# A change to a kernel

A Trainium2 kernel in Tile. Each change is traced through the code before it is run; then its result is given, and at the end why.

## The inputs

From the reference program:

~~~python
D_MODEL = 1024
BATCH = 1
SEQ = 512
DEPTH = 1
HEAD_DIM = 64
N_SB = 4
N_MOBA = 4
N_FOX = 4
N_DSA = 4
BRANCH_W = 4 * HEAD_DIM
N_BRANCH = 4
Q_BLOCK = 128
MOBA_BLOCK = 256
MOBA_TOPK = 3
MOBA_Q_CHUNK = 32
DSA_TOPK = 256
IDX_HEADS = 8
IDX_DIM = 32
T5_BUCKETS = 32
T5_MAX_DIST = 128
D_FF = 2816
CONV_W = 3
RMS_EPS = 1e-6
NEG_BIG = -1e30
IN_SIZES = (
    [BRANCH_W] * 3
    + [BRANCH_W] * 3
    + [BRANCH_W] * 3 + [N_FOX]
    + [BRANCH_W, HEAD_DIM, HEAD_DIM]
    + [IDX_HEADS * IDX_DIM, IDX_DIM, IDX_HEADS]
)
P_IN = int(sum(IN_SIZES))
IN_SPLITS = tuple(int(v) for v in np.cumsum(IN_SIZES)[:-1])
DEPTH_2 = 2
MIX_WIDTH = D_MODEL
N_GROUPS = 4
GROUP_WIDTH = MIX_WIDTH // N_GROUPS
EPS = 1e-6
ROPE_THETA = 10000.0
MLA_HEADS = 4
MLA_NOPE = 64
MLA_ROPE = 32
MLA_V = GROUP_WIDTH // MLA_HEADS
MLA_Q_LORA = 256
MLA_KV_LORA = 128
ATTN_BLOCK = 128
SG_HEADS = 4
SG_CHUNK = 128
SG_HALF = GROUP_WIDTH
HG_HEADS = 4
HG_KEY = 128
HG_VAL = GROUP_WIDTH // HG_HEADS
RET_QK = 64
def setup_inputs(seed=0):
    out = dict(first_inputs(seed))
    for name, value in second_inputs(seed + 1).items():
        if name != "x":
            out[name + "_2"] = value
    return out
def setup_inputs(seed=0):
    import zlib
    import numpy as np
    out = dict(_drawn_inputs(seed))
    spreads = {}
    factors = {}
    for name, (base, spread) in spreads.items():
        noise = np.random.default_rng([zlib.crc32(name.encode()), seed]).standard_normal(out[name].shape)
        drawn = base * np.exp(spread * noise) if base else spread * noise
        out[name] = __import__('jax').numpy.asarray(drawn.astype(out[name].dtype))
    for name, factor in factors.items():
        out[name] = (out[name] * factor).astype(out[name].dtype)
    return out
~~~

## The kernel

This version passes the check below. Parts that the changes do not touch are left out, as marked.

~~~python
import math
from contextlib import ExitStack, contextmanager
import numpy as np
import concourse.bass as bass
import concourse.tile as tile
from concourse import mybir
from concourse.bass import AP
F32 = mybir.dt.float32
F32R = mybir.dt.float32r
BF16 = mybir.dt.bfloat16
I32 = mybir.dt.int32
U32 = mybir.dt.uint32
AF = mybir.ActivationFunctionType
OP = mybir.AluOpType
AX = mybir.AxisListType
P = 128
T = 512
NT = 4
D = 1024
KD = 8
FF = 2816
KF = 22
NEG = -1e30
TAKEN = -3e38
def shape_constants():
# ... lines 26 to 74 left out
    for h in range(4):
        sel[h, h * 128:(h + 1) * 128] = -1
# ... lines 77 to 84 stand in the diff
class Stream:
    def __init__(self, gen, n, start, end, lane=""):
        self.gen, self.n, self.start, self.end, self.lane = gen, n, start, end, lane
# ... lines 88 to 93 stand in the diff
        nc = tc.nc
        pool = lambda **k: ctx.enter_context(tc.tile_pool(**k))
        self.cp = pool(name="cp", bufs=1)
        self.slots = {"H": 8, "X": 16, "T": 6}
        self.pools = dict.fromkeys(self.slots, pool(name="sp", bufs=1))
        self.rp = pool(name="rp", bufs=RAW)
        self.wp = pool(name="wp", bufs=SPL)
        self.tp = pool(name="tp", bufs=8)
        self.dp = pool(name="dp", bufs=1, space=bass.MemoryType.DRAM)
        self.n = 0
# ... lines 104 to 110 stand in the diff
        self.ones = cp.tile([P, 1], F32, name="ones")
        nc.vector.memset(self.ones, 1.0)
        self.mhalf = cp.tile([P, 16], F32, name="mhalf")
        nc.vector.memset(self.mhalf, -0.5)
        self.halfpi = cp.tile([P, 1], F32, name="halfpi")
        nc.vector.memset(self.halfpi, math.pi / 2)
        self.identb = cp.tile([P, P], BF16, name="identb")
        nc.vector.tensor_copy(self.identb, self.ident)
        self.identr = cp.tile([P, P], F32R, name="identr")
        nc.vector.tensor_copy(self.identr, self.ident)
    def push(self, gen, soon=False):
        w = Work(gen)
        self.queue.insert(1 if soon else len(self.queue), w)
# ... lines 124 to 155 stand in the diff
    PLACE = {"h": "H", "mix": "H", "xh": "X", "xl": "X", "mh": "X", "ml": "X", "uh": "U", "ul": "U",
             "qk": "W", "V": "W", "hq": "Q", "yh": "Y", "yl": "Y", "oh": "Y", "ol": "Y", "gate": "G"}
    SHORT = ("R", "sq", "g", "u", "hd", "cv", "rows", "out", "lv", "rst")
    def S(self, name="s", dt=F32):
        tag = self.PLACE.get(name, "T" if name in self.SHORT else "A" + self.lane)
        if tag not in self.slots:
            tag = "T"
        return self.pools[tag].tile([P, T], dt, name=self.nm(name), tag=tag, bufs=self.slots[tag])
    @contextmanager
    def phase(self, banks, **slots):
        pool = lambda **k: self.tc.tile_pool(name=self.nm("ph"), bufs=1, reuse_waits="tile", **k)
        with pool() as p, pool(space=bass.MemoryType.PSUM) as q:
            self.slots.update(slots)
            self.pools.update(dict.fromkeys(slots, p))
            self.banks, self.bank_pool = banks, q
            yield
        for t in slots:
# ... lines 173 to 184 stand in the diff
    def small(self, n, name="m"):
        return self.tp.tile([P, n], F32, name=self.nm(name), tag=f"t{n}")
    def copy(self, out, in_):
        self.flip ^= 1
        if self.flip:
            self.nc.scalar.activation(out, in_, AF.Copy)
        else:
            self.nc.vector.tensor_copy(out, in_)
    def split(self, src, hi, lo, scale=None):
        nc = self.nc
        if scale is None:
            nc.scalar.activation(hi, src, AF.Copy)
            nc.vector.tensor_tensor(lo, src, hi.bitcast(F32), op=OP.subtract)
        else:
            nc.scalar.activation(hi, src, AF.Copy, scale=scale)
            nc.vector.scalar_tensor_tensor(lo, src, scale, hi.bitcast(F32), op0=OP.mult, op1=OP.subtract)
# ... lines 201 to 206 stand in the diff
        for c0, n in segs:
            nc.sync.dma_start(rv[:, :, at:at + n],
                              W[k0 * P:(k0 + nk) * P, c0:c0 + n].rearrange("(k p) c -> p k c", p=P))
            at += n
        wh = self.wp.tile([P, 1024], F32R, name=self.nm("wh"), tag="wh")
        wl = self.wp.tile([P, 1024], F32R, name=self.nm("wl"), tag="wl")
        w = rep * ncol
        out = []
        for t in (wh, wl):
            out.append(t[:, :nk * w].rearrange("p (k c) -> p k c", k=nk))
        if rep == 1:
            self.split(raw[:, :nk * ncol], wh[:, :nk * w], wl[:, :nk * w])
        else:
# ... lines 220 to 225 stand in the diff
        step = max(1, min(K, 1024 // ncol))
        for k0 in range(0, K, step):
# ... lines 228 to 238 stand in the diff
        ps = [self.wps() for _ in range(nm)]
        for k0, nk, (h, l) in self.units(W, K, segs, rep):
            for j in range(nm):
                for k in range(nk):
# ... lines 243 to 249 stand in the diff
        shared = ncol <= 256
        if shared:
            ps = [self.wps() for _ in range(2)]
            ps = [ps[t // 2][:, (t % 2) * 256:(t % 2) * 256 + ncol] for t in range(NT)]
        else:
            ps = [self.wps()[:, :ncol] for _ in range(NT)]
        for k0, nk, (h, l) in self.units(W, K, segs):
            for t in range(NT):
                for k in range(nk):
                    s = slice(t * P, (t + 1) * P)
# ... lines 260 to 266 stand in the diff
        total = sum(ap.shape[0] for _, ap in parts)
        self.colt = self.cp.tile([P, total], F32, name="colt")
        self.col0 = {}
        at = 0
        groups = []
        for key, ap in parts:
            self.col0[key] = at
            r = 0
            while r < ap.shape[0]:
                g, o = divmod(at + r, P)
                n = min(P - o, ap.shape[0] - r)
                if g == len(groups):
                    groups.append([])
                groups[g].append((o, ap[r:r + n]))
                r += n
            at += ap.shape[0]
        for g, items in enumerate(groups):
            t = self.S("rows")
            rows = min(P, total - g * P)
# ... lines 286 to 290 left out
    def col(self, key, i=0):
        c = self.col0[key] + i
        return self.colt[:, c:c + 1]
    class Next:
        def __init__(self, net, gain, scales=(None,)):
            self.net, self.gain, self.scales = net, gain, scales
            self.hi, self.lo = [None] * KD, [None] * KD
            self.acc = [None] * len(scales)
        def add(self, k, t):
            net, nc = self.net, self.net.nc
            if self.gain is not None:
                self.hi[k], self.lo[k] = net.S("xh", F32R), net.S("xl", F32R)
                net.split(t, self.hi[k], self.lo[k], self.gain(k))
            for i, scale in enumerate(self.scales):
                sq = net.S("sq")
                if scale is None:
                    nc.scalar.activation(sq, t, AF.Square)
                else:
                    nc.scalar.activation(sq, t, AF.Square, scale=scale(k))
                if self.acc[i] is None:
# ... lines 311 to 323 stand in the diff
        nc = self.nc
        acc = None
        for t in tiles:
            sq = self.S(name)
            nc.scalar.activation(sq, t, AF.Square)
            if acc is None:
                acc = sq
            else:
                nc.vector.tensor_tensor(acc, acc, sq, op=OP.add)
        return acc
    def token_sums(self, accs):
        nc = self.nc
        p = self.ps()
        for i, acc in enumerate(accs):
            for t in range(NT):
                nc.tensor.matmul(p[:, i * NT + t:i * NT + t + 1], acc[:, t * P:(t + 1) * P], self.ones,
                                 start=True, stop=True)
        return p
    def rstd(self, p, n, width, eps=1e-6):
        nc = self.nc
        ms = self.small(n, "ms")
        nc.vector.tensor_scalar(ms, p, 1.0 / width, eps, op0=OP.mult, op1=OP.add)
        r = self.small(n, "r")
        nc.gpsimd.tensor_tensor(r, ms, self.mhalf[:, :n], op=OP.pow)
        return r
    def spread(self, r, name="R"):
        nc = self.nc
        hl = self.tp.tile([P, 4], F32R, name=self.nm("rh"), tag="rh"), self.tp.tile([P, 4], F32R, name=self.nm("rl"), tag="rl")
        self.split(r, *hl)
        p = self.ps()
        for t in range(NT):
            for i in range(2):
                nc.tensor.matmul(p[:, t * P:(t + 1) * P], hl[i][:, t:t + 1].to_broadcast([P, P]), self.identr,
                                 start=i == 0, stop=i == 1)
        R = self.S(name)
        nc.scalar.activation(R, p, AF.Copy)
        return R
    def to_ktiles(self, Y):
        nc = self.nc
        hi, lo = [], []
# ... lines 364 to 372 left out
    def load_x(self):
        nc, x = self.nc, self.a["x"]
        xin = [[self.S("xin") for _ in range(2)] for _ in range(NT)]
# ... lines 376 to 379 left out
    def enter(self, xin, key):
        nc = self.nc
        ss = self.small(8, "ss")
        for t in range(NT):
            for j in range(2):
                junk = self.S("junk")
                nc.scalar.activation(junk, xin[t][j], AF.Square, accum_out=ss[:, t * 2 + j:t * 2 + j + 1])
        s2 = self.small(4, "s2")
        v = ss.rearrange("p (t j) -> p t j", j=2)
        nc.vector.tensor_tensor(s2, v[:, :, 0], v[:, :, 1], op=OP.add)
        r = self.rstd(s2, NT, D)
        hi, lo = [], []
        self.xt = self.dp.tile([KD, P, T], F32, name="xt")
        for k in range(KD):
            p = self.ps()
            for t in range(NT):
                nc.tensor.transpose(p[:, t * P:(t + 1) * P], xin[t][k // 4][:, (k % 4) * P:(k % 4 + 1) * P], self.ident)
            a, b, c = self.S("xt"), self.S("xh", F32R), self.S("xl", F32R)
            nc.vector.tensor_copy(a, p)
            self.split(a, b, c, self.col(key, k))
# ... lines 400 to 406 stand in the diff
        nc.scalar.dma_start(tab[:32, :8], a["t5_bias"])
        th, tl = self.tp.tile([32, 8], F32R, name="tabh"), self.tp.tile([32, 8], F32R, name="tabl")
        self.split(tab[:32, :8], th, tl)
        cols = ((0, 512), (512, 128))
        oh = [self.S("oh") for _ in cols]
        ng = [self.S("ng") for _ in cols]
        ohr = []
        for i, (c0, n) in enumerate(cols):
            nc.scalar.dma_start(oh[i][:32, :n], a["buckets"][:, c0:c0 + n])
            ohr.append(self.S("ohr", F32R))
            nc.scalar.activation(ohr[i][:32, :n], oh[i][:32, :n], AF.Copy)
            nc.scalar.dma_start(ng[i][:, :n], a["future"][0:1, c0:c0 + n].to_broadcast([P, n]))
# ... lines 419 to 434 left out
    def first_consts(self):
# ... lines 436 to 444 left out
        self.causalb = self.cp.tile([P, P], BF16, name="causalb")
        self.nc.vector.tensor_copy(self.causalb, t[:, 3 * P:])
# ... lines 447 to 460 stand in the diff
        nc = self.nc
        def weights(t, h):
            n = (t + 1) * P
            p = self.ps()
            mm(h, t, p, n)
# ... lines 466 to 469 left out
            nm, sm = self.small(1, "nm"), self.small(1, "sm")
            if add is None:
# ... lines 472 to 493 left out
        for t in range(NT):
            for h in range(4):
                cur = weights(t, h)
                if last is not None:
                    values(*last)
                last = cur
                yield
        values(*last)
    def qk(self, q, k):
        def mm(h, t, p, n):
            rows = slice(64 * (h % 2), 64 * (h % 2) + 64)
# ... lines 505 to 524 stand in the diff
        def packed(s, t):
            return (t[0], t[1][:, :384], t[2][:, :256], t[1][:, 384:])[s]
        for pr in range(2):
            for hh in range(2):
                rows = slice(64 * hh, 64 * hh + 64)
                sp, wt = [None] * NT, [None] * NT
                sph, spl = [self.S("sph", F32R) for _ in range(3)], [self.S("spl", F32R) for _ in range(2)]
                spl.append(sph[2][:, 256:])
                wts = [self.S("wt") for _ in range(3)]
                for s in range(NT - 1, -1, -1):
                    n = T - s * P
                    p = self.ps()
                    nc.tensor.matmul(p[:, :n], k[pr][rows, s * P:(s + 1) * P], q[pr][rows, s * P:], start=True, stop=True)
# ... lines 538 to 572 left out
        nc.scalar.activation(e, e, AF.Exp, scale=-1.0)
# ... lines 574 to 598 left out
    def select_keys(self, iq, ik, iw, out):
        nc = self.nc
        for t in range(1, NT):
            n = (t + 1) * P
            acc = self.S("isc")
            for h in range(8):
                rows = slice(32 * (h % 4), 32 * (h % 4) + 32)
# ... lines 606 to 609 left out
                w = iw[:, t * 8 + h:t * 8 + h + 1]
                if h == 0:
                    nc.vector.tensor_scalar(acc[:, :n], e[:, :n], w, 0.0, op0=OP.mult, op1=OP.add)
                else:
                    nc.vector.scalar_tensor_tensor(acc[:, :n], e[:, :n], w, acc[:, :n], op0=OP.mult, op1=OP.add)
                yield
            nc.vector.tensor_tensor(acc[:, t * P:n], acc[:, t * P:n], self.causal, op=OP.add)
            oth = self.S("iso")
            for i in range(16):
                m8 = self.small(8, "m8")
                nc.vector.max(m8, acc[:, :n])
                nc.vector.match_replace(oth[:, :n], m8, acc[:, :n], TAKEN)
                acc, oth = oth, acc
# ... lines 623 to 637 stand in the diff
            def evac(j, p):
                m = mp * 4 + j
                if mixed[m] is None:
                    mixed[m] = self.S("mix")
                    nc.vector.scalar_tensor_tensor(mixed[m], G[m], 1.0, p, op0=OP.add, op1=OP.mult)
                else:
# ... lines 644 to 668 stand in the diff
        def ready(i, o, name):
            if keep is not None:
                keep(name, o)
# ... lines 672 to 678 stand in the diff
            o = [], []
            yield from self.stick_breaking(*qkv_sb, o)
            ready(0, o, "o_sb")
            self.t5_vectors()
            self.need(mb)
            q, k, V = qkv_mb
            z = [self.t5_tile(i) for i in range(4)]
            O = self.pair("O")
            yield from self.softmax_heads(self.qk(q, k), lambda hh, t: z[hh][:, 384 - P * t:512], value(V), O)
            ready(1, self.to_ktiles(O), "o_mb")
            self.need(fx)
            q, k, V = qkv_fx
# ... lines 691 to 724 left out
    def residual(self, W, K, xh, xl, h, factor=1.0, width=256, nxt=None):
        nc = self.nc
        for c0 in range(0, D, width):
            def evac(j, p):
                t = h[c0 // P + j]
                if factor == 1.0:
                    nc.vector.tensor_tensor(t, t, p, op=OP.add)
                else:
                    nc.vector.scalar_tensor_tensor(t, p, factor, t, op0=OP.mult, op1=OP.add)
                if nxt is not None:
                    nxt.add(c0 // P + j, t)
            yield from self.proj_a(W, K, [(c0, width)], xh, xl, evac)
# ... lines 737 to 748 stand in the diff
                def evac(j, p):
# ... lines 750 to 771 stand in the diff
        c0, c1 = self.col0["norm_final_g"], self.col0["ffn1_norm"]
        self.nc.vector.tensor_tensor(c, self.colt[:, c0:c0 + 8], self.colt[:, c1:c1 + 8], op=OP.mult)
# ... lines 774 to 796 stand in the diff
        for mp in range(11):
# ... lines 798 to 816 stand in the diff
    def layer_consts(self):
        t = self.S("layer")
# ... lines 819 to 855 left out
    def lower_bounds(self):
# ... lines 857 to 860 left out
        for l in range(2):
            self.lb.append(self.cp.tile([P, 4], F32, name=f"lb{l}"))
            self.omlb.append(self.cp.tile([P, 4], F32, name=f"omlb{l}"))
# ... lines 864 to 883 left out
    def gated_norm(self, O, gate, gain, centred):
# ... lines 885 to 888 left out
        if centred:
            mean = self.small(16, "gmean")
# ... lines 891 to 895 left out
        for t in range(NT):
            sq = self.S("osq")
            nc.gpsimd.tensor_tensor(sq[:, :256], O[t], O[t], op=OP.mult)
            nc.vector.tensor_reduce(ms[:, t * 4:t * 4 + 4], v(sq[:, :256]), axis=AX.X, op=OP.add)
        rs = self.rstd(ms, 16, 64)
        for t in range(NT):
            nc.gpsimd.tensor_tensor(gate[t], gate[t], gain, op=OP.mult)
# ... lines 903 to 918 stand in the diff
        nc.sync.dma_start(masks[:, :448], self.a["levels"])
        restart = [self.S("rst") for _ in range(2)]
        for i in range(2):
            nc.sync.dma_start(restart[i], self.a["restart"][:, i * T:(i + 1) * T])
        Of = [self.S("O") for _ in range(2)]
        O = [Of[t // 2][:, (t % 2) * 256:(t % 2 + 1) * 256] for t in range(NT)]
        for pr in range(2):
            (wf, F), (wq, Q) = env["f"][pr], env["q"][pr]
            self.need(wf, wq)
            K = []
            for j in range(2):
                h, f = pr * 2 + j, F[j]
                K.append(self.S("kk"))
# ... lines 932 to 947 left out
    def hgrn_head(self, h, kk, q, b64, b128, hv_work, Of, masks):
# ... lines 949 to 979 left out
        work, V = hv_work
# ... lines 981 to 1020 left out
    def retention(self, env, l, c):
        nc = self.nc
        (wq, q), (wk, k), (wv, V), (wg, G) = env["rq"], env["rk"], env["rv"], env["rg"]
# ... lines 1024 to 1031 left out
        for h in range(4):
            g = self.S("dec")
            nc.sync.dma_start(g, self.a["decay"][:, h * T:(h + 1) * T])
            rows = slice(64 * (h % 2), 64 * (h % 2) + 64)
# ... lines 1036 to 1055 left out
    def mla(self, env, l, c):
# ... lines 1057 to 1060 left out
        ms = self.small(8, "mms")
        nc.vector.tensor_scalar(ms[:, :4], p[:, :4], 1.0 / 256, 1e-6, op0=OP.mult, op1=OP.add)
        nc.vector.tensor_scalar(ms[:, 4:], p[:, 4:8], 1.0 / 128, 1e-6, op0=OP.mult, op1=OP.add)
        rr = self.small(8, "mr")
        nc.gpsimd.tensor_tensor(rr, ms, self.mhalf[:, :8], op=OP.pow)
        Rq, Rk = self.spread(rr[:, :4]), self.spread(rr[:, 4:])
        lh, ll = [], []
        for i in range(3):
            x, y = self.S("lh", F32R), self.S("ll", F32R)
            self.split(lat[i], x, y, self.col("mla_q_norm", 2 * l + i) if i < 2 else self.col("mla_kv_norm", l))
            lh.append(x)
            ll.append(y)
        cos, sin = self.load_rope(2), self.load_rope(3)
# ... lines 1074 to 1080 stand in the diff
            self.rotate(t, cos, sin, c["rot32"], rope)
            yield
        self.rotate(pe[0], cos, sin, c["rot32"], rope)
        wh, wl = self.wunit(a["mla_w_ukv_2"][l], 0, 1, [(0, 512)])
        V = self.pair("V")
        for h in range(4):
            p = self.ps()
            s = slice(h * P, (h + 1) * P)
            self.acc(p, wh[:, 0, s], wl[:, 0, s], lh[2], ll[2], True, True)
# ... lines 1090 to 1092 left out
            k.append(t)
# ... lines 1094 to 1100 left out
        def mm(h, t, p, n):
# ... lines 1102 to 1105 left out
    def spatial(self, env, l, c):
# ... lines 1107 to 1141 left out
        for h in range(4):
            p = self.ps()
            nc.tensor.matmul(p[:, :256], wt[h // 2][:, (h % 2) * P:(h % 2 + 1) * P], Vs[h // 2][:, (h % 2) * 256:(h % 2 + 1) * 256],
                             start=True, stop=True)
            b = self.col("sg_b_s", l * 4 + h)
# ... lines 1147 to 1149 left out
            yield
        env["yb"] = Y
    def mixer(self, h, l, norm, nxt, keep=None):
        with self.phase({"W": 2, "P1": 3, "P2": 3}, W=10, Q=8, Y=4, A1=MA, A2=MB):
            self.mixer_parts(h, l, norm, nxt, keep)
# ... lines 1155 to 1163 stand in the diff
        env["f"].append(tin(1696, name="hq"))
        env["q"].append(tin(1184, name="hq"))
        env["hg"] = rin(2208, AF.Silu)
        def more(at):
            if at == "half":
                env["rq"], env["rk"] = tin(2464, name="hq"), tin(2720, name="hq")
            elif at == "latent":
                env["rv"], env["rg"] = rin(2976, AF.Copy), rin(3232, AF.Silu)
            elif at == "all":
                env["u"], env["v"] = rin(416, AF.Gelu, name="hq"), rin(672, AF.Gelu, name="hq")
# ... lines 1174 to 1176 left out
        def part(name, y):
            y = self.to_ktiles(y)
            if keep is not None:
                keep(f"y{l}{name}", y)
            at = 256 * "abcd".index(name)
            left[0] -= 1
            self.push(self.residual(a["w_out_2"][l][at:at + 256], 2, *y, h, width=256, nxt=None if left[0] else nxt))
        def parts(*names):
            if not c:
                c.update(self.layer_consts())
            for name in names:
                yield from getattr(self, {"a": "mla", "b": "spatial", "c": "hgrn", "d": "retention"}[name])(env, l, c)
                part(name, env.pop("y" + name))
# ... lines 1190 to 1198 stand in the diff
            nc.sync.dma_start(pin[t], a["p_2"][l, 0, t * P:(t + 1) * P, :])
        ph, pl = self.to_ktiles(pin)
        for mp in range(4):
# ... lines 1202 to 1208 stand in the diff
                t = h[mp * 2 + j]
# ... lines 1210 to 1216 stand in the diff
        nc = self.nc
        if key is not None:
            r = self.rstd(self.token_sums(norm.acc)[:, :NT], NT, D)
            for k in range(KD):
                nc.scalar.activation(h[k], h[k], AF.Copy, scale=self.col(key, k))
        for t in range(NT):
            for j in range(2):
                p = self.ps()
# ... lines 1225 to 1227 left out
                if key is not None:
# ... lines 1229 to 1232 left out
    def load_columns(self):
# ... lines 1234 to 1236 left out
        self.columns([
            ("norm_mix_g", m(a["norm_mix_g"])), ("norm_ffn_g", m(a["norm_ffn_g"])), ("norm_final_g", v(a["norm_final_g"])),
# ... lines 1239 to 1244 left out
    def run(self, out):
        norm = self.next_norm("norm_ffn_g")
# ... lines 1247 to 1254 stand in the diff
        self.conv_ffn(h, norm, nxt)
        start = lambda n=nxt: self.between(h, n)
        for l in range(2):
            norm = self.next_norm("mix_norm", l)
            self.swiglu(h, start, "ffn1", l, norm)
# ... lines 1260 to 1269 stand in the diff
    "x", "norm_mix_g", "norm_ffn_g", "norm_final_g", "w_in", "fox_b_f", "t5_bias", "w_gate", "w_branch", "w_out",
    "w_up", "conv_w", "conv_b", "w_down", "p_2", "positions_2", "ffn1_norm_2", "ffn1_w_gate_2", "ffn1_w_up_2",
    "ffn1_w_down_2", "mix_norm_2", "w_in_2", "mla_q_norm_2", "mla_w_uq_2", "mla_kv_norm_2", "mla_w_ukv_2",
    "sg_ln_2", "sg_w_s_2", "sg_b_s_2", "hg_lb_logits_2", "hg_norm_2", "ret_norm_2", "w_out_2", "ffn2_norm_2",
    "ffn2_w_gate_2", "ffn2_w_up_2", "ffn2_w_down_2", "ple_norm_2", "ple_w_proj_2", "ple_w_gate_2", "final_norm_2",
]
def kernel(**inputs):
    import concourse.bacc as _bacc
    import concourse.tile as _tile
    from concourse.bass_utils import run_bass_kernel_spmd as _run
# ... lines 1280 to 1290 left out
~~~

## The check

Each version is built for the chip and then run in the instruction-level simulator with its race detector on. The run must end, and the outputs must be finite and agree with the reference within bounds. A version can fail by a data race, a semaphore race, a deadlock, NaN or inf, wrong values, a read of memory that it has not written, or a refusal by the build. The simulator fills memory that was never written with NaN and refuses most reads of bytes that still belong to an earlier tile. Tile gives a tile its slot at its first write; tiles of one tag take their slots in the order in which the code first writes them, while other ready work may be reordered; a deadlock over slots is found when the kernel is built. The race detector takes semaphore waits and drains, with what follows from them, as order. Queue order serves between TensorE's matmuls and transposes, except in the row-tile case below; on another engine it does not order a compute instruction's write after an earlier compute instruction's read, whatever the distance. It also counts as data races, when nothing orders them, two engines on one PSUM bank and 32-partition quadrant, reads included; two matmuls from different row tiles of one tiling mode into one bank and quadrant; and two Pool instructions in which different Q7 cores both read or both write the same 16 partitions, the cores being counted from each operand's start partition. A wait on an engine's compute instruction covers its earlier compute instructions. Most reads of SBUF or PSUM bytes last written under another tensor's name are refused, padding included.

## Change 1, to the kernel above

~~~diff
--- before.py
+++ after.py
@@ -77,8 +77,10 @@
     c["heads"] = sel
     return {k: np.ascontiguousarray(v.astype(f)) for k, v in c.items()}
 PASS = 0.2134 / 512
+LATE = 5.0, 10.0
 MA, MB = 15, 15
 RAW, SPL = 3, 3
+AHEAD, EVAC, BEHIND = 1000, -1000, 1000
 class Work:
     def __init__(self, gen):
         self.gen, self.done = gen, False
@@ -88,6 +90,9 @@
         self.at = 0.0
     def time(self):
         return self.start + (self.end - self.start) * self.at / self.n
+class Scale:
+    def __init__(self, R=None, r=None):
+        self.R, self.r = R, r
 class Net:
     def __init__(self, ctx, tc, a):
         self.tc, self.nc, self.a = tc, tc.nc, a
@@ -104,7 +109,12 @@
         self.flip = 0
         self.queue = []
         self.spent = 0.0
+        self.clock = 0.0
+        self.late = []
+        self.held = []
+        self.spare = []
         self.lane = ""
+        self.rank = None
         cp = self.cp
         self.ident = cp.tile([P, P], F32, name="ident")
         nc.sync.dma_start(self.ident, a["ident"])
@@ -124,32 +134,63 @@
         return w
     def step(self):
         w = self.queue[0]
+        own = self.tc.cur_priority
+        if self.rank is not None:
+            self.tc.cur_priority = self.rank
         try:
-            self.spent += next(w.gen)
+            t = next(w.gen)
+            self.spent += t
+            self.clock += t
+            self.run_late()
         except StopIteration:
             w.done = True
             self.queue.pop(0)
+        if self.rank is not None:
+            self.rank, self.tc.cur_priority = self.tc.cur_priority, own
+    def later(self, *items):
+        self.late += [(self.clock + t, f) for t, f in items]
+    def run_late(self, all=False):
+        while self.late and (all or self.clock >= self.late[0][0]):
+            self.late[0][1]()
+            self.late.pop(0)
+        if not self.late:
+            for evac, j, p in self.held:
+                evac(j, p)
+            self.held = []
+    def result(self, evac, j, p):
+        if self.late:
+            self.held.append((evac, j, p))
+        else:
+            evac(j, p)
     def need(self, *works):
         while not all(w.done for w in works):
             self.step()
+        if self.held:
+            self.run_late(True)
     def drain(self):
         while self.queue:
             self.step()
     def merge(self, streams, total, end):
         self.spent = 0.0
         live = list(streams)
+        tc = self.tc
+        for s in live:
+            s.rank = tc.cur_priority
+        self.rank = tc.cur_priority + EVAC
         while live:
             s = min(live, key=Stream.time)
             if self.queue and self.spent / total * end < s.time():
                 self.step()
                 continue
-            self.lane = s.lane
+            self.lane, tc.cur_priority = s.lane, s.rank
             try:
                 s.at += next(s.gen) or 1
             except StopIteration:
                 live.remove(s)
-            self.lane = ""
+            self.lane, s.rank = "", tc.cur_priority
         self.drain()
+        tc.cur_priority = max([self.rank] + [s.rank for s in streams])
+        self.rank = None
     def nm(self, s):
         self.n += 1
         return f"{s}{self.n}"
@@ -173,12 +214,12 @@
             del self.slots[t], self.pools[t]
     def bank(self, tag, name):
         if tag not in self.banks:
-            tag = "P" if tag[0] == "P" and "P" in self.banks else "W"
+            tag = next(t for t in ("P", "P2", "W") if t in self.banks)
         return self.bank_pool.tile([P, T], F32, name=self.nm(name), tag="b" + tag, bufs=self.banks[tag])
     def ps(self):
         return self.bank("P" + self.lane, "p")
     def wps(self):
-        return self.bank("W", "w")
+        return self.bank(self.spare.pop(0) if self.spare else "W", "w")
     def pair(self, name):
         t = [self.S(name) for _ in range(2)]
         return [t[i // 2][:, (i % 2) * 256:(i % 2 + 1) * 256] for i in range(4)]
@@ -201,6 +242,9 @@
     def wunit(self, W, k0, nk, segs, rep=1):
         nc = self.nc
         ncol = sum(n for _, n in segs)
+        own = self.tc.cur_priority
+        if self.rank is not None:
+            self.tc.cur_priority -= AHEAD
         raw = self.rp.tile([P, 1024], F32, name=self.nm("raw"), tag="raw")
         rv = raw[:, :nk * ncol].rearrange("p (k c) -> p k c", k=nk)
         at = 0
@@ -220,6 +264,7 @@
             v = [t[:, :nk * w].rearrange("p (k r c) -> p k r c", k=nk, r=rep) for t in (wh, wl)]
             for r in range(rep):
                 self.split(rv, v[0][:, :, r], v[1][:, :, r])
+        self.tc.cur_priority = own + 3
         return out
     def units(self, W, K, segs, rep=1):
         ncol = sum(n for _, n in segs) * rep
@@ -228,11 +273,15 @@
             nk = min(step, K - k0)
             yield k0, nk, self.wunit(W, k0, nk, segs, rep)
     def acc(self, out, wh, wl, xh, xl, first, last, swap=False, shared=False):
-        mm = self.nc.tensor.matmul
+        mm, tc = self.nc.tensor.matmul, self.tc
+        own = tc.cur_priority
+        if self.rank is not None:
+            tc.cur_priority += BEHIND
         prod = ((wh, xl), (wl, xh), (wh, xh))
         for i, (w, x) in enumerate(prod):
             l, r = (x, w) if swap else (w, x)
             mm(out, l, r, start=first and i == 0, stop=last and i == 2, skip_group_check=shared)
+        tc.cur_priority = own + 3
     def proj_a(self, W, K, segs, xh, xl, evac, rep=1, m=P):
         ncol = sum(n for _, n in segs) * rep
         nm = ncol // m
@@ -243,7 +292,7 @@
                     self.acc(ps[j][:m], h[:, k, j * m:(j + 1) * m], l[:, k, j * m:(j + 1) * m],
                              xh[k0 + k], xl[k0 + k], k0 + k == 0, k0 + k == K - 1)
                 if k0 + nk == K:
-                    evac(j, ps[j])
+                    self.result(evac, j, ps[j])
                 yield nk * 3 * T * PASS
     def proj_b(self, W, K, segs, xh, xl, evac):
         ncol = sum(n for _, n in segs)
@@ -260,7 +309,7 @@
                     self.acc(ps[t], h[:, k], l[:, k], xh[k0 + k][:, s], xl[k0 + k][:, s],
                              k0 + k == 0 and (not shared or t % 2 == 0), k0 + k == K - 1, swap=True, shared=shared)
                 if k0 + nk == K:
-                    evac(t, ps[t])
+                    self.result(evac, t, ps[t])
                 yield nk * 3 * ncol * PASS
     def columns(self, parts):
         nc = self.nc
@@ -311,13 +360,14 @@
                     self.acc[i] = sq
                 else:
                     nc.vector.tensor_tensor(self.acc[i], self.acc[i], sq, op=OP.add)
-        def finish(self):
+        def start(self):
             net = self.net
-            r = net.rstd(net.token_sums(self.acc)[:, :NT], NT, D)
-            return self.hi, self.lo, r, net.spread(r)
-        def ready(self):
-            hi, lo, _, R = self.finish()
-            return hi, lo, R
+            def rows():
+                self.r = net.rstd(net.token_sums(self.acc)[:, :NT], NT, D)
+            def tile():
+                self.R = net.spread(self.r)
+            net.later((LATE[0], rows), (LATE[1], tile))
+            return self
     def next_norm(self, key, l=0):
         return self.Next(self, lambda k: self.col(key, 8 * l + k))
     def sumsq(self, tiles, name="sq"):
@@ -400,7 +450,12 @@
             nc.scalar.dma_start(self.xt[k], a)
             hi.append(b)
             lo.append(c)
-        return hi, lo, r, self.spread(r)
+        x = Scale(r=r)
+        x.hi, x.lo = hi, lo
+        def tile():
+            x.R = self.spread(r)
+        self.later((LATE[0], tile))
+        return x
     def t5_vectors(self):
         nc, a = self.nc, self.a
         tab = self.S("tab")
@@ -447,14 +502,14 @@
         self.causal = t[:, 3 * P:]
         self.onesq = self.cp.tile([P, P], F32, name="onesq")
         self.nc.vector.memset(self.onesq, 1.0)
-    def to_tiles(self, R, scale, out, m=P, name="qk"):
+    def to_tiles(self, x, scale, out, m=P, name="qk"):
         nc = self.nc
         def evac(j, p):
             t = self.S(name)
             if scale == 1.0:
-                nc.vector.tensor_tensor(t[:m], p[:m], R[:m], op=OP.mult)
+                nc.vector.tensor_tensor(t[:m], p[:m], x.R[:m], op=OP.mult)
             else:
-                nc.vector.scalar_tensor_tensor(t[:m], p[:m], scale, R[:m], op0=OP.mult, op1=OP.mult)
+                nc.vector.scalar_tensor_tensor(t[:m], p[:m], scale, x.R[:m], op0=OP.mult, op1=OP.mult)
             out.append(t)
         return evac
     def softmax_heads(self, mm, add, V, O, masked=False):
@@ -505,20 +560,20 @@
             self.nc.tensor.matmul(p[:, :n], q[h // 2][rows, t * P:(t + 1) * P], k[h // 2][rows, :n],
                                   start=True, stop=True)
         return mm
-    def heads_in(self, W, c0, xh, xl, r, R, extra=0):
+    def heads_in(self, W, c0, x, extra=0):
         nc = self.nc
         q, k, V = [], [], []
         ex = self.small(NT * extra, "ex") if extra else None
         def evac(t, p):
             if t == 0:
                 V.extend(self.pair("V"))
-            nc.scalar.activation(V[t], p[:, :256], AF.Copy, scale=r[:, t:t + 1])
+            nc.scalar.activation(V[t], p[:, :256], AF.Copy, scale=x.r[:, t:t + 1])
             if extra:
-                nc.vector.tensor_scalar_mul(ex[:, t * extra:(t + 1) * extra], p[:, 256:256 + extra], r[:, t:t + 1])
+                nc.vector.tensor_scalar_mul(ex[:, t * extra:(t + 1) * extra], p[:, 256:256 + extra], x.r[:, t:t + 1])
         def work():
-            yield from self.proj_a(W, KD, [(c0, 256)], xh, xl, self.to_tiles(R, 0.125, q))
-            yield from self.proj_a(W, KD, [(c0 + 256, 256)], xh, xl, self.to_tiles(R, 1.0, k))
-            yield from self.proj_b(W, KD, [(c0 + 512, 256 + extra)], xh, xl, evac)
+            yield from self.proj_a(W, KD, [(c0, 256)], x.hi, x.lo, self.to_tiles(x, 0.125, q))
+            yield from self.proj_a(W, KD, [(c0 + 256, 256)], x.hi, x.lo, self.to_tiles(x, 1.0, k))
+            yield from self.proj_b(W, KD, [(c0 + 512, 256 + extra)], x.hi, x.lo, evac)
         return self.push(work()), q, k, V, ex
     def stick_breaking(self, q, k, V, o):
         nc = self.nc
@@ -623,15 +678,15 @@
                 yield
             nc.vector.tensor_scalar(oth[:, :n], acc[:, :n], -2e38, NEG, op0=OP.is_gt, op1=OP.mult)
             out[t] = oth
-    def gate(self, i, xh, xl, R, G):
+    def gate(self, i, x, G):
         nc, W = self.nc, self.a["w_gate"][0, i]
         for mp in range(4):
             def evac(j, p):
                 t = self.S("gate")
-                nc.vector.tensor_tensor(t, p, R, op=OP.mult)
+                nc.vector.tensor_tensor(t, p, x.R, op=OP.mult)
                 nc.scalar.activation(t, t, AF.Tanh, scale=0.5)
                 G.append(t)
-            yield from self.proj_a(W, KD, [(mp * 256, 256)], xh, xl, evac)
+            yield from self.proj_a(W, KD, [(mp * 256, 256)], x.hi, x.lo, evac)
     def branch(self, i, G, o, mixed):
         nc, W = self.nc, self.a["w_branch"][0, i]
         for mp in range(2):
@@ -644,25 +699,25 @@
                     nc.vector.scalar_tensor_tensor(G[m], G[m], 1.0, p, op0=OP.add, op1=OP.mult)
                     nc.gpsimd.tensor_tensor(mixed[m], mixed[m], G[m], op=OP.add)
             yield from self.proj_a(W, 2, [(mp * 512, 512)], *o, evac)
-    def first_mixer(self, xh, xl, r, R, nxt, keep=None):
+    def first_mixer(self, x, nxt, keep=None):
         nc, a = self.nc, self.a
         W = a["w_in"][0]
         iq, ik, dq, dk = [], [], [], []
         iw = self.small(32, "iw")
         dv = self.S("dv")
         def evac_v(t, p):
-            nc.scalar.activation(dv[:, t * 64:(t + 1) * 64], p[:, :64], AF.Copy, scale=r[:, t:t + 1])
-            nc.vector.tensor_scalar_mul(iw[:, t * 8:(t + 1) * 8], p[:, 64:72], r[:, t:t + 1])
-        self.push(self.proj_a(W, KD, [(2948, 32)], xh, xl, self.to_tiles(R, 1.0, ik), rep=4))
-        self.push(self.proj_a(W, KD, [(2692, 256)], xh, xl, self.to_tiles(R, 1.0, iq)))
-        index = self.push(self.proj_b(W, KD, [(2628, 64), (2980, 8)], xh, xl, evac_v))
-        sb, *qkv_sb, _ = self.heads_in(W, 0, xh, xl, r, R)
-        mb, *qkv_mb, _ = self.heads_in(W, 768, xh, xl, r, R)
+            nc.scalar.activation(dv[:, t * 64:(t + 1) * 64], p[:, :64], AF.Copy, scale=x.r[:, t:t + 1])
+            nc.vector.tensor_scalar_mul(iw[:, t * 8:(t + 1) * 8], p[:, 64:72], x.r[:, t:t + 1])
+        self.push(self.proj_a(W, KD, [(2948, 32)], x.hi, x.lo, self.to_tiles(x, 1.0, ik), rep=4))
+        self.push(self.proj_a(W, KD, [(2692, 256)], x.hi, x.lo, self.to_tiles(x, 1.0, iq)))
+        index = self.push(self.proj_b(W, KD, [(2628, 64), (2980, 8)], x.hi, x.lo, evac_v))
+        sb, *qkv_sb, _ = self.heads_in(W, 0, x)
+        mb, *qkv_mb, _ = self.heads_in(W, 768, x)
         G = [[] for _ in range(4)]
-        gates = [self.push(self.gate(0, xh, xl, R, G[0]))]
-        fx, *qkv_fx, f = self.heads_in(W, 1536, xh, xl, r, R, extra=4)
-        self.push(self.proj_a(W, KD, [(2308, 256)], xh, xl, self.to_tiles(R, 0.125, dq)))
-        ds = self.push(self.proj_a(W, KD, [(2564, 64)], xh, xl, self.to_tiles(R, 1.0, dk), rep=2))
+        gates = [self.push(self.gate(0, x, G[0]))]
+        fx, *qkv_fx, f = self.heads_in(W, 1536, x, extra=4)
+        self.push(self.proj_a(W, KD, [(2308, 256)], x.hi, x.lo, self.to_tiles(x, 0.125, dq)))
+        ds = self.push(self.proj_a(W, KD, [(2564, 64)], x.hi, x.lo, self.to_tiles(x, 1.0, dk), rep=2))
         self.first_consts()
         mixed = [None] * KD
         value = lambda V: lambda hh, s: V[s][:, hh * 64:hh * 64 + 64]
@@ -672,7 +727,7 @@
             self.need(gates[i])
             self.push(self.branch(i, G[i], o, mixed), soon=True)
             if i < 3:
-                gates.append(self.push(self.gate(i + 1, xh, xl, R, G[i + 1])))
+                gates.append(self.push(self.gate(i + 1, x, G[i + 1])))
         sel = [None] * NT
         def attention():
             self.need(sb)
@@ -737,12 +792,11 @@
     def conv_ffn(self, h, norm, nxt):
         nc, a = self.nc, self.a
         with self.phase({"W": 8}, U=44):
-            xh, xl, _, R = norm.finish()
-            self.conv_hidden(h, xh, xl, R, nxt)
-    def conv_hidden(self, h, xh, xl, R, nxt):
-        nc, a = self.nc, self.a
+            self.conv_hidden(h, norm.start(), nxt)
+    def conv_hidden(self, h, x, nxt):
+        nc = self.nc
         uh, ul = [], []
-        W = a["w_up"][0]
+        W = self.a["w_up"][0]
         for mp in range(11):
             res = {}
             for part in range(2):
@@ -750,22 +804,22 @@
                     m = mp * 2 + j
                     c = part * KF + m
                     t, u = self.S("hd"), self.S("cv")
-                    nc.vector.tensor_tensor(t, p, R, op=OP.mult)
+                    nc.vector.tensor_tensor(t, p, x.R, op=OP.mult)
                     nc.scalar.activation(u, t, AF.Identity, bias=self.col("conv_b", c), scale=self.col("conv_w", 88 + c))
                     nc.vector.scalar_tensor_tensor(u[:, 1:], t[:, :T - 1], self.col("conv_w", 44 + c), u[:, 1:], op0=OP.mult, op1=OP.add)
                     nc.vector.scalar_tensor_tensor(u[:, 2:], t[:, :T - 2], self.col("conv_w", c), u[:, 2:], op0=OP.mult, op1=OP.add)
                     res[part, j] = u
-                self.push(self.proj_a(W, KD, [(part * FF + mp * 256, 256)], xh, xl, evac))
+                self.push(self.proj_a(W, KD, [(part * FF + mp * 256, 256)], x.hi, x.lo, evac))
                 self.drain()
             for j in range(2):
                 g, u = res[0, j], res[1, j]
                 nc.scalar.activation(g, g, AF.Gelu)
                 nc.gpsimd.tensor_tensor(u, u, g, op=OP.mult)
-                x, y = self.S("uh", F32R), self.S("ul", F32R)
-                self.split(u, x, y)
-                uh.append(x)
-                ul.append(y)
-        self.push(self.residual(a["w_down"][0], KF, uh, ul, h, nxt=nxt))
+                a, b = self.S("uh", F32R), self.S("ul", F32R)
+                self.split(u, a, b)
+                uh.append(a)
+                ul.append(b)
+        self.push(self.residual(self.a["w_down"][0], KF, uh, ul, h, nxt=nxt))
         self.drain()
     def next_between(self):
         c = self.cp.tile([P, 8], F32, name="cc")
@@ -774,23 +828,25 @@
         return self.Next(self, lambda k: c[:, k:k + 1], (None, lambda k: self.col("norm_final_g", k)))
     def between(self, h, norm):
         nc = self.nc
-        p = self.token_sums(norm.acc)
-        r1 = self.rstd(p[:, :NT], NT, D)
-        sq = self.small(4, "sq")
-        nc.vector.tensor_tensor(sq, r1, r1, op=OP.mult)
-        nc.vector.tensor_tensor(sq, p[:, NT:2 * NT], sq, op=OP.mult)
-        r2 = self.rstd(sq, NT, D)
-        rr = self.small(4, "rr")
-        nc.vector.tensor_tensor(rr, r1, r2, op=OP.mult)
-        RR, R1 = self.spread(rr), self.spread(r1)
-        for k, t in enumerate(h):
-            nc.vector.scalar_tensor_tensor(t, t, self.col("norm_final_g", k), R1, op0=OP.mult, op1=OP.mult)
-        return norm.hi, norm.lo, RR
+        def rows():
+            p = self.token_sums(norm.acc)
+            norm.r1 = self.rstd(p[:, :NT], NT, D)
+            sq = self.small(4, "sq")
+            nc.vector.tensor_tensor(sq, norm.r1, norm.r1, op=OP.mult)
+            nc.vector.tensor_tensor(sq, p[:, NT:2 * NT], sq, op=OP.mult)
+            norm.r = self.small(4, "rr")
+            nc.vector.tensor_tensor(norm.r, norm.r1, self.rstd(sq, NT, D), op=OP.mult)
+        def tile():
+            norm.R = self.spread(norm.r)
+            R1 = self.spread(norm.r1)
+            for k, t in enumerate(h):
+                nc.vector.scalar_tensor_tensor(t, t, self.col("norm_final_g", k), R1, op0=OP.mult, op1=OP.mult)
+        self.later((LATE[0], rows), (LATE[1], tile))
+        return norm
     def swiglu(self, h, norm, which, l, nxt):
         with self.phase({"W": 8}, U=44):
-            xh, xl, R = norm()
-            self.swiglu_hidden(h, xh, xl, R, which, l, nxt)
-    def swiglu_hidden(self, h, xh, xl, R, which, l, nxt):
+            self.swiglu_hidden(h, norm(), which, l, nxt)
+    def swiglu_hidden(self, h, x, which, l, nxt):
         nc, a = self.nc, self.a
         Wg, Wu, Wd = (a[f"{which}_w_{n}_2"][l] for n in ("gate", "up", "down"))
         uh, ul = [], []
@@ -798,19 +854,19 @@
             g = []
             def evac_g(j, p):
                 t = self.S("g")
-                nc.vector.tensor_tensor(t, p, R, op=OP.mult)
+                nc.vector.tensor_tensor(t, p, x.R, op=OP.mult)
                 nc.scalar.activation(t, t, AF.Silu)
                 g.append(t)
             def evac_u(j, p):
                 u = self.S("u")
-                nc.vector.tensor_tensor(u, p, R, op=OP.mult)
+                nc.vector.tensor_tensor(u, p, x.R, op=OP.mult)
                 nc.vector.tensor_tensor(u, u, g[j], op=OP.mult)
-                x, y = self.S("uh", F32R), self.S("ul", F32R)
-                self.split(u, x, y)
-                uh.append(x)
-                ul.append(y)
-            self.push(self.proj_a(Wg, KD, [(mp * 256, 256)], xh, xl, evac_g))
-            self.push(self.proj_a(Wu, KD, [(mp * 256, 256)], xh, xl, evac_u))
+                hi, lo = self.S("uh", F32R), self.S("ul", F32R)
+                self.split(u, hi, lo)
+                uh.append(hi)
+                ul.append(lo)
+            self.push(self.proj_a(Wg, KD, [(mp * 256, 256)], x.hi, x.lo, evac_g))
+            self.push(self.proj_a(Wu, KD, [(mp * 256, 256)], x.hi, x.lo, evac_u))
             self.drain()
         self.push(self.residual(Wd, KF, uh, ul, h, 0.5, nxt=nxt))
         self.drain()
@@ -903,16 +959,16 @@
             nc.vector.tensor_tensor(v(O[t]), v(O[t]), b(rs, t), op=OP.mult)
             nc.gpsimd.tensor_tensor(O[t], O[t], gate[t], op=OP.mult)
         return O
-    def rows_in(self, W, c0, xh, xl, r, func, out, name="V"):
+    def rows_in(self, W, c0, x, func, out, name="V"):
         nc = self.nc
         def evac(t, p):
             if t == 0:
                 out.extend(self.pair(name))
-            nc.scalar.activation(out[t], p, func, scale=r[:, t:t + 1])
-        return self.push(self.proj_b(W, KD, [(c0, 256)], xh, xl, evac)), out
-    def tiles_in(self, W, c0, xh, xl, R, m=P, n=256, name="qk"):
+            nc.scalar.activation(out[t], p, func, scale=x.r[:, t:t + 1])
+        return self.push(self.proj_b(W, KD, [(c0, 256)], x.hi, x.lo, evac)), out
+    def tiles_in(self, W, c0, x, m=P, n=256, name="qk"):
         out = []
-        return self.push(self.proj_a(W, KD, [(c0, n)], xh, xl, self.to_tiles(R, 1.0, out, m, name), m=m)), out
+        return self.push(self.proj_a(W, KD, [(c0, n)], x.hi, x.lo, self.to_tiles(x, 1.0, out, m, name), m=m)), out
     def hgrn(self, env, l, c):
         nc = self.nc
         masks = self.S("lv")
@@ -1074,7 +1130,7 @@
         rope = slice(64, 96)
         q, k = [], []
         queries = self.push(self.proj_a(a["mla_w_uq_2"][l], 2, [(0, 384)], lh[:2], ll[:2],
-                                        self.to_tiles(Rq, 96 ** -0.5, q, 96, "mq"), m=96))
+                                        self.to_tiles(Scale(Rq), 96 ** -0.5, q, 96, "mq"), m=96))
         yield
         self.need(queries)
         for t in q:
@@ -1155,9 +1211,10 @@
     def mixer_parts(self, h, l, norm, nxt, keep):
         nc, a = self.nc, self.a
         W = a["w_in_2"][l]
-        xh, xl, r, R = norm.finish()
-        tin = lambda c0, **k: self.tiles_in(W, c0, xh, xl, R, **k)
-        rin = lambda c0, func, **k: self.rows_in(W, c0, xh, xl, r, func, [], **k)
+        x = norm.start()
+        self.spare = ["W", "W", "P1", "P2"]
+        tin = lambda c0, **k: self.tiles_in(W, c0, x, **k)
+        rin = lambda c0, func, **k: self.rows_in(W, c0, x, func, [], **k)
         env = {"f": [tin(1440, name="hq")], "q": [tin(928, name="hq")]}
         env["hv"] = rin(1952, AF.Copy)
         env["cq"], env["ckv"], env["pe"] = tin(0), tin(256, n=128), tin(320, n=96, m=96)
@@ -1190,9 +1247,8 @@
         self.merge([Stream(parts("c"), 34, 0.05, 0.8, "1"), Stream(parts("a", "d", "b"), 50, 0.3, 0.95, "2")], 180.0, 1.0)
     def ple(self, h, l, norm, nxt):
         with self.phase({"W": 4, "P": 4}, Y=4, A=8):
-            xh, xl, _, R = norm.finish()
-            self.ple_terms(h, l, xh, xl, R, nxt)
-    def ple_terms(self, h, l, xh, xl, R, nxt):
+            self.ple_terms(h, l, norm.start(), nxt)
+    def ple_terms(self, h, l, x, nxt):
         nc, a = self.nc, self.a
         pin = self.pair("pin")
         for t in range(NT):
@@ -1202,7 +1258,7 @@
             g = []
             def evac_g(j, p):
                 t = self.S("g")
-                nc.vector.tensor_tensor(t, p, R, op=OP.mult)
+                nc.vector.tensor_tensor(t, p, x.R, op=OP.mult)
                 nc.scalar.activation(t, t, AF.Tanh, scale=0.5)
                 g.append(t)
             def evac_p(j, p):
@@ -1210,7 +1266,7 @@
                 nc.vector.scalar_tensor_tensor(g[j], g[j], 1.0, p, op0=OP.add, op1=OP.mult)
                 nc.vector.scalar_tensor_tensor(t, g[j], 0.5, t, op0=OP.mult, op1=OP.add)
                 nxt.add(mp * 2 + j, t)
-            self.push(self.proj_a(a["ple_w_gate_2"][l], KD, [(mp * 256, 256)], xh, xl, evac_g))
+            self.push(self.proj_a(a["ple_w_gate_2"][l], KD, [(mp * 256, 256)], x.hi, x.lo, evac_g))
             self.push(self.proj_a(a["ple_w_proj_2"][l], 2, [(mp * 256, 256)], ph, pl, evac_p))
             self.drain()
     def store(self, h, out, norm=None, key=None):
@@ -1247,8 +1303,7 @@
         with self.phase({"W": 4, "P": 4}, W=14, G=8, Y=4, A=19):
             xin = self.load_x()
             self.load_columns()
-            xh, xl, r, R = self.enter(xin, "norm_mix_g")
-            h = self.first_mixer(xh, xl, r, R, norm)
+            h = self.first_mixer(self.enter(xin, "norm_mix_g"), norm)
             self.rope_tables(self.layer_consts())
             self.lower_bounds()
         nxt = self.next_between()
@@ -1260,10 +1315,10 @@
             nxt = self.next_norm("ffn2_norm", l)
             self.mixer(h, l, norm, nxt)
             norm = self.next_norm("ple_norm", l)
-            self.swiglu(h, nxt.ready, "ffn2", l, norm)
+            self.swiglu(h, nxt.start, "ffn2", l, norm)
             nxt = self.next_norm("ffn1_norm", 1) if l == 0 else self.Next(self, None)
             self.ple(h, l, norm, nxt)
-            start = nxt.ready
+            start = nxt.start
         with self.phase({"W": 8}):
             self.store(h, out, nxt, "final_norm")
 _INS = [
~~~

### Trace

1. Hunks in order.
 - Constants `LATE`, `AHEAD`, `EVAC`, `BEHIND`; class `Scale`; `Net` gains `clock`, `late`, `held`, `spare`, `rank`.
 - `step` runs at priority `rank`, advances `clock`, calls `run_late`; `result` holds evacuations; `need` flushes them; `merge` keeps a priority per stream.
 - `bank` falls back P, P2, W; `wps` takes tags from `spare`.
 - `wunit` and `acc` shift the priority.
 - `proj_a` and `proj_b` evacuate through `result`.
 - `Next.start`, `enter` and `between` postpone the row scale and the tile R (tags t4, rh, rl, T, one PSUM bank each).
 - `to_tiles`, `heads_in`, `gate`, `rows_in`, `tiles_in` and the layer bodies take an object `x` and read `x.R`, `x.r` late.
 - `mixer_parts` sets `self.spare = ["W", "W", "P1", "P2"]`.
 - `run` passes `nxt.start`.

2. Is `x.R` always set before an evacuation reads it? One pass over 512 columns counts 0.2134. With 256 columns `step` is min(8, 1024 // 256) = 4, so each yield is 4 * 3 * 0.2134 = 2.561. Trips: (k0=0, j=0) 2.56; (0, 1) 5.12; (4, 0) 7.68; (4, 1) 10.24. `run_late` follows each yield: `rows` runs at 5.12, `tile` at 10.24. The results of j=0 and j=1 come at trips 3 and 4, before the clock update, so `if self.late` holds both. After trip 4 `late` is empty, and `for evac, j, p in self.held` runs both, after `self.R` exists. The margin over LATE[1] is 0.24, far above float rounding.

3. Can `drain` end with evacuations still held, since it has no flush? In `conv_hidden` the queue holds one 256-column projection, which ends at 10.24, so `res[part, j]` is filled before `res[0, j]` is read. The held closure reads `part` and `mp` late, but it runs inside the same `drain`, before either loop variable moves. `swiglu_hidden` and `ple_terms` queue the gate projection first, with the same four trips; `g[j]` exists before `evac_u` or `evac_p`.

4. The first phase. `enter` postpones only `tile`, at +5. The first work is `[(2948, 32)]` with `rep=4`: ncol 128, `step` 8, one yield of 8 * 3 * 0.2134 = 5.12. Its single evacuation is held, then `tile` runs, then the evacuation. `x.r` is set at once by `Scale(r=r)`. Should a `need` see completed work with held results, `self.run_late(True)` runs the rest.

5. PSUM slots while evacuations are held. Phases with `{"W": 8}`: `ps()` has lane "", the tag "P" is absent, "P2" is absent, so it falls to W. Two held banks, one for `rows`, and in `between` two spreads: 5 of 8. In the `{"W": 4, "P": 4}` phases two W banks are held and the late work uses P. Neither can block on itself.

6. The mixer has W 2, P1 3, P2 3. The first four `wps` calls: "f" takes W, W; "q" takes P1, P2; "hv" (256 columns, two shared banks) takes W, W again. Late work uses lane "", so P2 by `next(t for t in ("P", "P2", "W") if t in self.banks)`. Does "hv" wait for banks whose evacuation needs R, while R waits for a bank? R takes P2, not W, and is written at the end of "f", before "q" first writes P2. The merge confirms the order: stream "c" starts at 0.05, and 7.68 / 180 = 0.0427 is below it, so trip 4 of "f" is taken before any stream runs. "q" then keeps one bank in each of P1 and P2 until its evacuation, which no longer waits. Stream "c" calls `self.need(wf, wq)` before its head work, so that loan ends.

7. SBUF tags. R and `sq` are in T with 6 slots. In the mixer the old accumulator is last read by `token_sums` at 5.12, then R is written; masks and the two restart tiles come later. In `between` two accumulators are freed by `rows` before RR and R1 are written. No held evacuation writes T before R. The [P, 4] scale tiles are tag t4 with 8 buffers; `between` makes r1, sq, rr and four inside two `rstd` calls: seven, most short-lived. That closes without pressure.

8. Does `between` change the values? `rows` forms r1, then sum2 * r1², then r2, and rr = r1 * r2, as the removed lines did. `norm.R` spreads rr, and h is scaled by the final-norm gain and R1 inside `tile`. The next writer of h is `residual` of the same `swiglu`, pushed only after all hidden projections have drained; h is therefore scaled first. Its `norm.hi` was split from the unscaled tiles earlier, as the formula requires.

9. Could priorities reorder dependent matmuls? `acc` sets own + 1000 and returns to own + 3, so successive groups rise together. The three products into one bank region write the same bytes, and the framework tracks write-after-write. In shared `proj_b` the odd t has no `start` and depends on the even t's clearing its bits first: the Trainium skill's PSUM page says a `first_mm` clears the whole bank × quadrant, so a reversed order would drop a sum. The first write of the bank tile is the even t's matmul, and both t write one PSUM tile in one bank, where Tile keeps TensorE's matmuls in traced order, so nothing makes the odd one ready earlier.

10. Priorities and slots. `wunit` lowers by 1000, so loads run ahead, but tags raw, wh and wl keep code order with 3 slots each, and dependencies come from the code. `wunit` ends at `own + 3` even where it traced more instructions; that only makes ranks overlap. `step` saves and restores `own`; `merge` takes the maximum at its end. An order of ready work changes, not a dependency.

11. Bank conflicts. The P2 bank lent to "q" passes on to head matmuls of other row tiles. The evacuation between, on VectorE, is the release it waits for, so two row tiles never meet there. `rows`, `tile` and `between` add no new operand form: the same matmuls, copies and the Pool `pow` on SBUF tiles, moved in time.

12. Leftovers. Every former `finish` or `ready` caller in the diff now uses `start`; the last `start = nxt.start` after layer 1 is never called, and `store` reads `norm.acc` itself. `Scale(Rq)` serves the one direct `to_tiles` call. Lines 1174-1176 and 691-724 are left out and are not judged.

13. Forecast: no certain fault. The riskiest new access is an evacuation's read of `x.R`, closed by `if self.late: self.held.append(...)` and by the 10.24 against 10.0 count; next is the mixer's loan of P1 and P2, closed by R being written before "q". What remains is the priority shifts' effect on slot scheduling. A pass is expected.

Verdict before the run: it passes the check (chance of passing: 77 in 100).

### Result

The version passed the check.

## Why change 1 passed

A near version deadlocked:

~~~text
DeadlockException: Deadlock detected!
Tile p1993_10033 (needed by I-10034, InstMatmult from kernel.py::389) is waiting for a slot of tag 'bW' of pool 'ph1987' (bufs=2); all of that tag's slots are held by w1988_10001, w1989_10002.
Tile wh2061_10420 (needed by I-10422, InstActivation from kernel.py::237) is waiting for a slot of tag 'wh' of pool 'wp' (bufs=3); all of that tag's slots are held by wh2036_10222, wh2045_10302, wh2055_10377.
Tile raw2095_10597 (needed by I-10598, InstDMACopy from kernel.py::252) is waiting for a slot of tag 'raw' of pool 'rp' (bufs=3); all of that tag's slots are held by raw2060_10418, raw2076_10497, raw2086_10550.
[cut]
~~~

From that version to this one:

~~~diff
--- before.py
+++ after.py
@@ -215,5 +215,5 @@
     def bank(self, tag, name):
         if tag not in self.banks:
-            tag = "P" if tag[0] == "P" and "P" in self.banks else "W"
+            tag = next(t for t in ("P", "P2", "W") if t in self.banks)
         return self.bank_pool.tile([P, T], F32, name=self.nm(name), tag="b" + tag, bufs=self.banks[tag])
     def ps(self):
~~~

The tightest place is the mixer, whose phase opens `{"W": 2, "P1": 3, "P2": 3}`. "f" takes both W banks. Its two results are held by `if self.late` until `rows` and `tile` have run, and both of those need a bank themselves, through `ps()` with an empty lane, tag "P".

Here "P" is not in the phase, so `next(t for t in ("P", "P2", "W") if t in self.banks)` gives P2. The late work then needs nothing that "f" holds, `x.R` is written, and the evacuations release W.

The near version kept the old fallback: with no "P" in the phase, tag "P" went to "W". Its message shows the result: `p1993_10033` waits for 'bW' (bufs=2), held by `w1988_10001` and `w1989_10002`. The name counter fits `rows`: w1988 and w1989, then raw, wh and wl of the first unit, then p1993 from `token_sums` at 5.12. The W banks wait for evacuations that need R, and R waits for a W bank. The wh and raw waits are likely backlog behind that cycle.

The deciding rule is that a slot of a tag comes free only once every access to the tile that holds it is done; the message shows both W slots still held. The near build gave no program; this version's pass is in the simulator only.

On a chip. No chip run of this version is shown, and a pass in the simulator leaves that open.

The trace in hindsight. The forecast was right. Step 6 decided it: it asked whether R waits for a bank held for R and closed it with the P2 fallback, the very line that separates the deadlocked version.

Step 5 is false for the first phase in "two W banks are held": `rep=4` on 32 columns gives ncol 128, so `nm` is 1 and one bank is held. Step 7 is false in "four inside two `rstd` calls: seven": each call makes ms and r, and r1 is one of those, so with sq and rr there are 6 tiles of t4, under 8 buffers. Step 1 is false for `enter` in "postpone the row scale": `enter` computes r at once and postpones only the tile R, as step 4 says. Step 12 is false as worded in "the one direct `to_tiles` call": `first_mixer` also calls `to_tiles` directly, with x; `Scale(Rq)` serves the printed call that has only a tile R.

Step 11 rested partly on left-out head code. The pass settles that point for the simulator, and step 13's doubt over slot scheduling for the build.

To carry over. When evacuations are held until a postponed computation has run, check which bank tag that computation falls back to in each phase, and that the held results do not fill it.
